# A change to a kernel

A Trainium2 kernel in raw Bass. Each change is traced through the code before it is run; then its result is given, and at the end why.

## The inputs

From the reference program:

~~~python
D_MODEL = 1024
BATCH = 1
SEQ = 256
DEPTH = 2
DEC_BATCH = 8
DEC_SEQ = 4
PAST_LEN = 1024
PAGE_SIZE = 128
N_HEADS = 8
N_KV = 2
HEAD_DIM = 64
GROUP = N_HEADS // N_KV
CMP_LEN = 32
CMP_STRIDE = 16
SEL_BLOCK = 64
N_SEL = 16
WINDOW = 512
Q_BLOCK = 128
ROPE_THETA = 10000.0
SSM_HEADS = 8
SSM_HEAD_DIM = 64
SSM_INNER = SSM_HEADS * SSM_HEAD_DIM
SSM_GROUPS = 2
SSM_STATE = 64
SSM_CONV = 4
SSM_CONV_DIM = SSM_INNER + 2 * SSM_GROUPS * SSM_STATE
SSM_CHUNK = 128
SC_DIM = 512
SC_WIDTH = 3
N_BRANCH = 3
BRANCH_DIM = 512
D_FF = 2816
N_EXPERTS = 8
TOP_K = 2
D_FF_EXPERT = 3584
N_DENSE = (DEPTH + 1) // 2
N_MOE = DEPTH // 2
EPS = 1e-6
NEG_INF = -1e30
FORCED_SCORE = 1e4
Q_DIM = N_HEADS * HEAD_DIM
KV_DIM = N_KV * HEAD_DIM
SPLITS = (Q_DIM, 6 * KV_DIM, 3 * N_HEADS, SSM_INNER, SSM_CONV_DIM, SSM_HEADS, SC_DIM, SC_DIM, SC_DIM, N_BRANCH * D_MODEL)
IN_DIM = sum(SPLITS)
kernel_name = 'nsa_ssd_shortconv_gated_hybrid_step'
~~~

The reference program's inputs, by name, type and shape:

~~~text
x_prompt: float32 [1, 256, 1024]
x_sample: float32 [8, 4, 1024]
cache_nsa_pages: float32 [2, 80, 128, 4, 2, 64]
cache_nsa_window: float32 [2, 8, 512, 2, 2, 64]
state_ssm: float32 [2, 8, 8, 64, 64]
state_ssm_conv: float32 [2, 8, 3, 768]
state_shortconv: float32 [2, 8, 2, 512]
page_table: int32 [8, 8]
norm_mix: float32 [2, 1024]
w_in: float32 [2, 1024, 7200]
q_norm: float32 [2, 64]
k_norm: float32 [2, 3, 64]
w_cmp: float32 [2, 2, 32, 64, 64]
ssm_conv_w: float32 [2, 4, 768]
ssm_conv_b: float32 [2, 768]
ssm_dt_bias: float32 [2, 8]
ssm_a_log: float32 [2, 8]
ssm_d: float32 [2, 8]
ssm_norm: float32 [2, 512]
sc_conv_w: float32 [2, 3, 512]
w_branch: float32 [2, 3, 512, 1024]
w_out: float32 [2, 1024, 1024]
norm_ffn: float32 [2, 1024]
ffn_w_gate: float32 [1, 1024, 2816]
ffn_w_up: float32 [1, 1024, 2816]
ffn_w_down: float32 [1, 2816, 1024]
moe_router: float32 [1, 1024, 8]
moe_w_gate: float32 [1, 8, 1024, 3584]
moe_w_up: float32 [1, 8, 1024, 3584]
moe_w_down: float32 [1, 8, 3584, 1024]
~~~

## The kernel

This version passes the check below. Parts that the changes do not touch are left out, as marked.

~~~python
import math
from contextlib import ExitStack
import numpy as np
import concourse.bass as bass
from concourse import mybir
D, DEPTH = 1024, 2
TP, NB, TD = 256, 8, 4
TS = NB * TD
T = TP + TS
PAST, PAGE, WIN = 1024, 128, 512
NPG = PAST // PAGE
NH, NKV, HD, GRP = 8, 2, 64, 4
STRIDE, NCS, NCP = 16, 63, 15
# ... lines 14 to 17 left out
P = 128
KD = D // P
HALF = NB // 2
# ... lines 21 to 35 stand in the diff
assert (MIX_BLOCKS % BPS, FFN_BLOCKS % BPS, EXP_BLOCKS % BPS, EXP_SLOTS % RING) == (0, 0, 0, 0)
TILES = [(0, 128), (128, 128), (256, 32)]
NCHUNK = 3
def constants():
# ... lines 40 to 57 left out
    pos = np.concatenate([np.arange(TP), PAST + np.tile(np.arange(TD), NB)]).astype(np.float32)
# ... lines 59 to 80 left out
    sb[:TS] = same
    c["same2"] = sb
# ... lines 83 to 89 stand in the diff
    for br in range(3):
        for r in range(GRP):
# ... lines 92 to 109 left out
XBCW = 3 + TP + NB * (3 + TD)
SCW = 2 + TP + NB * (2 + TD)
def build(nc, xT_in, consts, params, wstream, page_table, kc_pages, vc_pages, slc_pages, win_kT, win_v, win_rows,
# ... lines 113 to 115 left out
    V, A = nc.vector, nc.scalar
    with ExitStack() as ctx:
# ... lines 118 to 121 left out
        xT_ = sb("xT", KD * T)
        xn_ = sb("xn", KD * T)
        tmp_ = sb("tmp", KD * T)
# ... lines 125 to 128 left out
        pages = sb("pages", 3 * 4096)
# ... lines 130 to 133 left out
        REG = 12100
        reg = sb("phase_region", REG)
        ptab = sb("ptab", NB * NPG, i32)
        passes = sb("passes", 3 * 16, i32)
        def view(t, off, *dims):
            n = int(np.prod(dims))
            ap = t[:, off:off + n]
            if len(dims) == 2:
                ap = ap.rearrange("p (a b) -> p a b", b=dims[1])
            elif len(dims) == 3:
                ap = ap.rearrange("p (a b c) -> p a b c", b=dims[1], c=dims[2])
            elif len(dims) == 4:
                ap = ap.rearrange("p (a b c d) -> p a b c d", b=dims[1], c=dims[2], d=dims[3])
            return ap
        xT, xn, tmp = (view(t, 0, KD, T) for t in (xT_, xn_, tmp_))
        oN, oS, oC = (view(t, 0, 4, T) for t in (oN_, oS_, oC_))
        class Region:
            def __init__(self, at):
                self.at = at
            def __call__(self, *dims):
                ap = view(reg, self.at, *dims)
                self.at += int(np.prod(dims))
                assert self.at <= REG, self.at
                return ap
# ... lines 158 to 161 left out
        gates = ra(3, 24)
        small = ra(3, 32)
# ... lines 164 to 171 left out
        rp = Region(scratch)
# ... lines 173 to 175 left out
        rs_ = Region(scratch)
        qbd = rs_(NB, 32)
        vc = rs_(HALF, P)
# ... lines 179 to 181 left out
        PT_c = rs_(P)
        imp, drop, tie, m1 = rs_(NMID), rs_(NMID), rs_(NMID), rs_(4)
# ... lines 184 to 203 stand in the diff
        cp = rd(GRP * P)
        xdt = rd(SSMI)
        xtl = rd(SSMI)
        btok = rd(P)
        hT = rd(GRP, HD)
        acs = rd(2 * NH)
# ... lines 210 to 215 stand in the diff
        rm = Region(0)
# ... lines 217 to 231 left out
        def PR(l, name, i=0, n=1):
            a, _ = PAR_AT[name]
            a += l * N_PAR + i
            return par[:, a:a + n]
        def bc(ap, axis, n):
            a = ap.unsqueeze(axis)
            shape = list(a.shape)
            shape[axis] = n
            return a.to_broadcast(shape)
# ... lines 241 to 243 left out
        w_full = [sem(f"w_full{i}") for i in range(RING)]
        w_free = [sem(f"w_free{i}") for i in range(RING)]
        pg_full = [sem(f"pg_full{i}") for i in range(3)]
# ... lines 247 to 257 stand in the diff
        MOE_USES = 32
        assert MOE_USES % 8 == 0
        def filled(key, it=None):
            u = use_of[key]
            n = u // 8 + 1
            return bank_full[u % 8], n if it is None else it * (MOE_USES // 8) + n
        def released(key, it=None, back=0):
            u = use_of[key]
            n = u // 8 + 1 - back * (MOE_USES // 8)
            return bank_free[u % 8], n if it is None else it * (MOE_USES // 8) + n
        def bank_of(key):
            return psum[use_of[key] % 8]
        def free(key):
            return bank_free[use_of[key] % 8]
        DOWN = ((0, 3), (3, 3), (6, 2))
        FILLS = [(l, hf, what) for l in range(DEPTH) for hf in range(2) for what in ("kc", "vc", "slc0", "slc1", "win")]
# ... lines 274 to 278 left out
        def page_slot(f):
            return 4096 * fill_at[f][0]
# ... lines 281 to 283 left out
        def _(pe):
# ... lines 285 to 306 left out
            def product(key, n, rhs, width=T, w=wblock):
                ps, done = bank(key)
                for k in range(n):
                    wb, release = w()
                    mm = nc.tensor.matmul(ps[:, 0:width], wb, rhs(k), start=(k == 0), stop=(k == n - 1))
                    if release is not None:
                        mm.then_inc(release, 1)
                mm.then_inc(done, 1)
# ... lines 315 to 321 left out
            for l in range(DEPTH):
# ... lines 323 to 401 left out
                def unit_out(n):
# ... lines 403 to 414 left out
                    for r in range(GRP):
                        for kc in range(nkc):
                            v = vcp[0:w, g * HD:(g + 1) * HD] if br == 0 else vtok[:, kc, br, g * HD:(g + 1) * HD]
                            mm = nc.tensor.matmul(ps[:, r * HD:(r + 1) * HD], PT_p[0:w, kc, r * P:(r + 1) * P], v,
# ... lines 419 to 427 stand in the diff
                for qt in range(2):
# ... lines 429 to 433 left out
                for hf in range(2):
# ... lines 435 to 443 left out
                    for bi in range(HALF):
# ... lines 445 to 450 stand in the diff
                    ps, done = bank(("Tc", l, hf))
# ... lines 452 to 459 left out
                    for br, ncol in ((1, PAST), (2, WIN)):
# ... lines 461 to 480 left out
                        for bi in range(HALF):
# ... lines 482 to 487 stand in the diff
                            for i in range(4):
                                mm = nc.tensor.transpose(ps[:, i * P:(i + 1) * P], S_s[:, 512 * c + i * P:512 * c + (i + 1) * P], ident)
# ... lines 490 to 495 stand in the diff
                            for c in range(4 * nk):
                                nc.tensor.matmul(ps[32 * bi:32 * bi + 32, 0:P], PT_s[:, c, 32 * bi:32 * bi + 32],
# ... lines 498 to 502 left out
                    ps, done = bank(("oT", l, hf))
# ... lines 504 to 511 stand in the diff
                    up = C("upto0") if c < 2 else C("upto2", TS)
                    all_ = C("ones") if c < 2 else C("same2", TS)
                    pe.wait_ge(S["xbcc_ready"], l + 1)
# ... lines 515 to 616 left out
                mm = nc.tensor.matmul(o, C("before", n)[:, 0:n], mask[0:n, tt, :], start=(tt == 0), stop=True)
# ... lines 618 to 705 left out
            pe.wait_ge(*released(("dn", 2), n_pass - 1))
            to_slots("yt_last")
            pe.wait_ge(*released(("yt_last", 1), n_pass - 1))
            pe.wait_ge(*released(("sp", 2), n_pass - 1))
            scatter("sc_last")
# ... lines 711 to 732 stand in the diff
                for s in range(first, last):
                    pos = (PRE_SLOTS + s) % RING
                    sp.wait_ge(w_free[pos], i * (EXP_SLOTS // RING) + (PRE_SLOTS + s) // RING)
# ... lines 736 to 743 left out
            sp.wait_ge(S["x_ready"], 4)
            sp.dma_start(y_out, xT_[:, :]).then_inc(S["y_done"], 16)
# ... lines 746 to 791 stand in the diff
                    pool.dma_start(conv_out[l, :, t, 3:27].rearrange("p (b k) -> p b k", b=NB),
                                   xbcp[:, t, 3 + TP:].rearrange("p (b k) -> p b k", b=NB)[:, :, TD:TD + 3]).then_inc(S["cc_done"], 16)
                for t in range(4):
                    pool.dma_start(sc_out[l, :, t, 0:2], chp[:, t, TP:TP + 2]).then_inc(S["cc_done"], 16)
# ... lines 796 to 802 stand in the diff
                pool.wait_ge(S["y_ready"], l + 1)
# ... lines 804 to 812 stand in the diff
            chain, marks = [0], [0]
            def link(ins):
                chain[0] += 1
                ins.then_inc(S["act_chain"], 1)
                act.wait_ge(S["act_chain"], chain[0])
            def copy(out, in_):
                return A.activation(out, in_, ACT.Copy)
            def evac(key, out, cols, rows=P, name=None):
                act.wait_ge(*filled(key))
                ps = bank_of(key)
                src = ps[0:rows, 0:cols]
                if len(out.shape) == 3:
                    src = src.rearrange("p (a b) -> p a b", b=out.shape[2])
                copy(out, src).then_inc(free(key), 1)
            def signal(name):
                marks[0] += 1
                k = marks[0] % MARKS
                A.activation(mark[0:1, k:k + 1], eps[0:1, :], ACT.Copy).then_inc(S[name], 1)
            eps = C("eps")
            act.wait_ge(S["const_in"], 32)
            act.wait_ge(S["x_in"], 16)
            act.wait_ge(S["pool_zero"], 1)
            def rms(l, which):
                A.activation(tmp_[:, :], xT_[:, :], ACT.Square).then_inc(S["sq_ready"], 1)
                act.wait_ge(*filled(("ss", l, which)))
                ps = bank_of(("ss", l, which))
                A.activation(std[:, :], ps[:, 0:T], ACT.Sqrt, bias=eps, scale=1.0 / D).then_inc(free(("ss", l, which)), 1)
            for l in range(DEPTH):
# ... lines 841 to 871 left out
                copy(gB.rearrange("p a b c -> p (a b c)"), ps[:, 0:384]).then_inc(free(("gB", l)), 1)
                for kind, (o, op) in enumerate(((kcT, kcTp), (vcT, vcTp))):
                    evac(("cmp", l, 0, kind), o, HALF * NCS)
                    evac(("cmpp", l, kind), op[:, 0:NCP], NCP)
# ... lines 876 to 881 stand in the diff
                    act.wait_ge(S["smax"], 12 * l + n + 1)
                    for r in range(GRP):
# ... lines 884 to 889 stand in the diff
                    signal("pt_ready")
                for qt in range(2):
                    evac(("ot", l, qt), oN[:, :, qt * P:(qt + 1) * P], 512)
                for hf in range(2):
                    it = 2 * l + hf
                    if hf == 1:
# ... lines 896 to 898 left out
                        signal("vcT_ready")
                    evac(("vct", l, hf), vc[0:NCS, :, :], 512, NCS)
# ... lines 901 to 938 stand in the diff
                    n = TILES[c][1]
                    cc = NCHUNK * l + c
                    w = NH * n
                    act.wait_ge(S["tl_sub"], cc + 1)
                    A.activation(tail[0:n, :], tail[0:n, :], ACT.Exp).then_inc(S["tl_ready"], 1)
                    act.wait_ge(S["seg_ready"], cc + 1)
                    A.activation(eB[:, 0:w], eB[:, 0:w], ACT.Exp).then_inc(S["eb_ready"], 1)
                    A.activation(decay[0:n, 0:w], decay[0:n, 0:w], ACT.Exp).then_inc(S["dec_exp"], 1)
# ... lines 947 to 952 stand in the diff
                A.activation(std[:, :], ps[:, 0:T], ACT.Sqrt, bias=eps, scale=1.0 / SSMI).then_inc(free(("yss", l)), 1)
                act.wait_ge(S["mix_done"], l + 1)
                act.wait_ge(S["hs_done"], 16 * (l + 1))
                act.wait_ge(S["hp_done"], 16 * (l + 1))
# ... lines 957 to 1014 left out
        def _(dve):
            chain, marks = [0], [0]
            def link(ins):
                chain[0] += 1
                ins.then_inc(S["dve_chain"], 1)
                dve.wait_ge(S["dve_chain"], chain[0])
            def signal(name):
                marks[0] += 1
                k = MARKS + marks[0] % MARKS
                V.memset(mark[0:1, k:k + 1], 0.0).then_inc(S[name], 1)
            dve.wait_ge(S["const_in"], 32)
            dve.wait_ge(S["x_in"], 16)
            V.memset(std[:, :], 0.0)
            V.memset(reg[:, :], 0.0).then_inc(S["pool_zero"], 1)
            def rms(l, which, w):
                dve.wait_ge(*released(("ss", l, which)))
                link(V.reciprocal(std[:, :], std[:, :]))
                for k in range(KD):
                    last = V.scalar_tensor_tensor(xn[:, k, :], xT[:, k, :], PR(l, w, k), std[:, :], ALU.mult, ALU.mult)
                last.then_inc(S["xn_ready"], 1)
                dve.wait_ge(S["xn_ready"], 2 * l + which + 1)
            for l in range(DEPTH):
# ... lines 1037 to 1068 left out
                def unit_out(n):
# ... lines 1070 to 1079 left out
                    src = ps[:, 0:256].rearrange("p (r d) -> p r d", r=GRP)
                    dst = otok[:, qt, :, g, :]
                    out = dst if br == 0 else otmp
                    V.tensor_tensor(out, src, bc(coef, 2, HD), ALU.mult).then_inc(free(("O", l, n)), 1)
# ... lines 1084 to 1092 stand in the diff
                link(V.memset(qbd, 0.0))
                for g in range(NKV):
                    gd = slice(HD * g, HD * g + HD)
                    last = V.tensor_copy(qbd[gd, :, 16 * g:16 * g + 16].rearrange("p b (r t) -> p b r t", r=GRP),
                                         qkv[gd, 0:GRP, TP:T].rearrange("p r (b t) -> p b r t", b=NB))
                last.then_inc(S["qbd_ready"], 1)
                for hf in range(2):
                    it = 2 * l + hf
                    dve.wait_ge(*filled(("Sc", l, hf)))
                    ps = bank_of(("Sc", l, hf))
# ... lines 1103 to 1108 stand in the diff
                    dve.wait_ge(*filled(("imp", l, hf)))
                    ps = bank_of(("imp", l, hf))
                    V.tensor_reduce(imp, ps[:, 4:4 + 4 * NMID].rearrange("p (b k) -> p b k", k=4), AX.X, ALU.add)\
                        .then_inc(free(("imp", l, hf)), 1)
# ... lines 1113 to 1121 left out
                    for br, ncol in ((1, PAST), (2, WIN)):
# ... lines 1123 to 1132 left out
                        dve.wait_ge(*released(("Sn", l, hf, br)))
                        if br == 1:
                            mid = S_s[:, SEL:SEL * (NMID + 1)].rearrange("p (b k) -> p b k", k=SEL)
                            link(V.tensor_tensor(mid, mid, bc(drop, 2, SEL), ALU.add))
# ... lines 1137 to 1142 stand in the diff
                        ps = bank_of(("Os", l, hf, br))
                        V.tensor_scalar(orow[:, br, :], ps[:, 0:P], srs[:, br:br + 1], None, ALU.mult)\
                            .then_inc(free(("Os", l, hf, br)), 1)
                        dve.wait_ge(*released(("Os", l, hf, br)))
# ... lines 1147 to 1149 left out
                    for g in range(NKV):
                        gd = slice(HD * g, HD * g + HD)
                        acc = [osam[gd, k, :].rearrange("p (b r t) -> p b r t", b=HALF, r=GRP) for k in range(2)]
                        for br in range(3):
# ... lines 1154 to 1164 left out
                            if br == 2:
                                t0 = TP + 16 * hf
# ... lines 1167 to 1175 stand in the diff
                dve.wait_ge(S["sp_exp"], l + 1)
                link(V.tensor_scalar(sp_z, sp_e, 2.0, None, ALU.add))
# ... lines 1178 to 1183 left out
                link(V.scalar_tensor_tensor(sp_p, sp_p, 1.0, sp_z, ALU.add, ALU.mult))
                link(V.tensor_scalar(sp_v, sp_v, 0.0, None, ALU.max))
# ... lines 1186 to 1198 stand in the diff
                            pin, pout = src[:, j, k:k + TP], dst[:, j, 0:TP]
                            sin_ = src[:, j, pad + TP:].rearrange("p (b k) -> p b k", b=NB)[:, :, k:k + TD]
                            sout = dst[:, j, TP:T].rearrange("p (b k) -> p b k", b=NB)
                            wk = PR(l, w, k * tiles + j)
                            for a, o in ((pin, pout), (sin_, sout)):
                                if k == 0:
                                    last = V.tensor_scalar(o, a, wk, None, ALU.mult)
                                else:
                                    last = V.scalar_tensor_tensor(o, a, wk, o, ALU.mult, ALU.add)
                        link(last)
                    if bias:
                        for j in range(tiles):
                            last = V.tensor_scalar(dst[:, j, :], dst[:, j, :], PR(l, bias, j), None, ALU.add)
# ... lines 1212 to 1237 stand in the diff
                    w = NH * n
# ... lines 1239 to 1241 left out
                    V.tensor_tensor(d3, bc(up, 1, NH), bc(dta[0:n, c, :], 2, n), ALU.mult).then_inc(S["dD_ready"], 1)
# ... lines 1243 to 1246 left out
                    V.tensor_tensor(tail[0:n, :], acs[0:n, NH:], acs[0:n, 0:NH], ALU.subtract).then_inc(S["tl_sub"], 1)
# ... lines 1248 to 1254 left out
                    V.tensor_tensor(d3, d3, bc(mk, 1, NH), ALU.add).then_inc(S["seg_ready"], 1)
# ... lines 1256 to 1281 left out
                    if c == 2:
                        dve.wait_ge(S["btok_ready"], cc + 1)
                        V.tensor_tensor(bm[0:n, :, :], bc(btok[0:n, :], 1, NB), bc(C("in_batch", TS), 2, P), ALU.mult)\
                            .then_inc(S["bm_ready"], 1)
                    dve.wait_ge(S["xbcc_ready"], l + 1)
                    for g in range(NKV):
# ... lines 1288 to 1296 stand in the diff
                        for g in range(NKV):
                            gd = slice(HD * g, HD * g + HD)
                            new = ps[gd, 0:256].rearrange("p (h d) -> p h d", h=GRP)
                            if c == 0:
                                last = V.tensor_copy(hT[gd, :, :], new)
                            else:
                                e3 = eB[gd, 0:w].rearrange("p (h t) -> p h t", h=NH)[:, 4 * g:4 * g + 4, n - 1]
                                link(V.tensor_tensor(hT[gd, :, :], hT[gd, :, :], bc(e3, 2, HD), ALU.mult))
                                last = V.tensor_tensor(hT[gd, :, :], hT[gd, :, :], new, ALU.add)
# ... lines 1306 to 1308 left out
                    else:
                        dve.wait_ge(*filled(("hsd", l, 0)))
                        for g in range(NKV):
                            gd = slice(HD * g, HD * g + HD)
                            e4 = eB[gd, 0:w].rearrange("p (h b t) -> p h b t", h=NH, b=NB)[:, 4 * g:4 * g + 4, :, TD - 1]
                            last = V.tensor_tensor(hs[gd, :, :, :], hs[gd, :, :, :],
                                                   bc(e4.rearrange("p h b -> p b h"), 3, HD), ALU.mult)
                        link(last)
                        for b2 in range(NB // 2):
                            dve.wait_ge(*filled(("hsd", l, b2)))
                            ps = bank_of(("hsd", l, b2))
                            hv = hs[:, 2 * b2:2 * b2 + 2, :, :]
# ... lines 1321 to 1327 stand in the diff
                    last = V.scalar_tensor_tensor(oS[:, j, :], oS[:, j, :], PR(l, "ssm_norm", j), std[:, :], ALU.mult, ALU.mult)
                last.then_inc(S["oS_ready"], 1)
# ... lines 1330 to 1382 left out
            V.tensor_tensor(mask, rs1, rs2, ALU.add).then_inc(S["cnt_ready"], 1)
            V.tensor_tensor(re, rm2, rm1, ALU.subtract).then_inc(S["re_sub"], 1)
# ... lines 1385 to 1407 left out
            link(V.tensor_tensor(le, bc(en3, 1, 16), bc(C("iota")[:, 0:16], 2, NE), ALU.is_le))
# ... lines 1409 to 1412 left out
            link(V.tensor_tensor(tabf[:, 16:32], C("iota")[:, 0:16], tabf[:, 16:32], ALU.subtract))
# ... lines 1414 to 1416 left out
            V.tensor_copy(passes[0:1, :], tabf[0:1, :]).then_inc(S["table_ready"], 1)
# ... lines 1418 to 1455 left out
def blocks(w):
    K, N = w.shape
    return w.reshape(K // P, P, N // P, P).transpose(2, 0, 1, 3)
def head_tiles(cols):
    return cols.reshape(NKV, GRP, HD).transpose(1, 0, 2).reshape(-1)
def weight_stream(a):
    out = np.empty((N_SLOTS * BPS, P, P), np.float32)
    at = 0
    def put(b):
        nonlocal at
        b = b.reshape(-1, P, P)
        out[at:at + len(b)] = b
        at += len(b)
    for l in range(DEPTH):
# ... lines 1470 to 1475 left out
        cm = np.zeros((2, 32, P, P), np.float32)
# ... lines 1477 to 1488 stand in the diff
        for m in range(KD):
# ... lines 1490 to 1504 left out
    def put(l, name, v):
        at, n = PAR_AT[name]
        out[:, l, at:at + n] = v.reshape(P, n)
# ... lines 1508 to 1517 left out
        put(l, "dt_bias", np.tile(a["ssm_dt_bias"][l], (P, 1)))
# ... lines 1519 to 1544 left out
    n_pool = pg.shape[1]
# ... lines 1546 to 1549 left out
    win = a["cache_nsa_window"].reshape(DEPTH, NB, WIN, 2, P)
# ... lines 1551 to 1584 left out
    return tuple(np.ascontiguousarray(v) for v in (
        y[:TP].reshape(1, TP, D), y[TP:].reshape(NB, TD, D), nsa_p, nsa_s, win_p, win_s, ssm_p, ssm_s,
        conv_p, conv_s, sc_p, sc_s))
~~~

## The check

Each version is built for the chip and then run in the instruction-level simulator with its race detector on. The run must end, and the outputs must be finite and agree with the reference within bounds. A version can fail by a data race, a semaphore race, a deadlock, NaN or inf, wrong values, a read of memory that it has not written, or a refusal by the build. The simulator fills memory that was never written with NaN and refuses most reads of bytes that still belong to an earlier tile. The race detector takes semaphore waits and drains, with what follows from them, as order. Queue order serves between TensorE's matmuls and transposes, except in the row-tile case below; on another engine it does not order a compute instruction's write after an earlier compute instruction's read, whatever the distance. It also counts as data races, when nothing orders them, two engines on one PSUM bank and 32-partition quadrant, reads included; two matmuls from different row tiles of one tiling mode into one bank and quadrant; and two Pool instructions in which different Q7 cores both read or both write the same 16 partitions, the cores being counted from each operand's start partition. A wait on an engine's compute instruction covers its earlier compute instructions. Most reads of SBUF or PSUM bytes last written under another tensor's name are refused, padding included.

## Change 1, to the kernel above

~~~diff
--- before.py
+++ after.py
@@ -21,15 +21,19 @@
 BPS = 16
 RING = 6
 MARKS = 32
-CAP = 96
+CAP = 128
 MAX_PASSES = NE + 2 * (TP + NB * TD) // (CAP + 1)
 SLOTF = BPS * P
-NQKV, NREST = 10, 22
+NQKV = 10
+REST = ([("x", j) for j in range(6)] + [("z", j) for j in range(4)] + [(k, j) for j in range(4) for k in "ch"]
+        + [("b", j) for j in range(4)])
+NREST, REST1 = len(REST), 12 + 5
 NCMPB = 64
 MIX_BLOCKS = NQKV * KD + 2 * NCMPB + NREST * KD + 3 * KD * KD + 12 * KD + KD * KD
 NFD, NFE = FF // P, FE // P
 FFN_BLOCKS = NFD * 3 * KD
 EXP_BLOCKS = NFE * 3 * KD
+LAYER_SLOT = [0, (MIX_BLOCKS + FFN_BLOCKS) // BPS]
 PRE_SLOTS = (2 * MIX_BLOCKS + FFN_BLOCKS) // BPS
 EXP_SLOTS = EXP_BLOCKS // BPS
 N_SLOTS = PRE_SLOTS + NE * EXP_SLOTS
@@ -83,7 +87,7 @@
     bc = np.zeros((P, NB), np.float32)
     bc[:TS] = tb[:, None] == np.arange(NB)[None, :]
     c["in_batch"] = bc
-    c["iota"] = np.broadcast_to(np.arange(T, dtype=np.float32), (P, T))
+    c["iota"] = np.broadcast_to(np.arange(3 * CAP, dtype=np.float32), (P, 3 * CAP))
     c["before"] = (i[:, None] < i[None, :]).astype(np.float32)
     c["exp_rank"] = np.broadcast_to(NE - np.arange(NE, dtype=np.float32), (P, NE))
     sel = np.zeros((P, 12, P), np.float32)
@@ -184,20 +188,22 @@
         orow = rs_(3, P)
         smx, ssm, srs = rs_(4), rs_(4), rs_(4)
         osam = rs_(2, HALF * 16)
+        rt_ = Region(REG - 2 * T - 4 * SCW - 4 * NB * 2 - 6 * NB * 3)
+        assert rt_.at >= max(rp.at, rs_.at)
+        scc = rt_(2, T)
+        chp = rt_(4, SCW)
+        sc_st = rt_(4, NB * 2)
+        cv_st = rt_(6, NB * 3)
+        xbcp = view(tmp_, 0, 6, XBCW)
         rb = Region(0)
         dt = rb(3, NH)
         dta = rb(3, NH)
         sp_v, sp_e, sp_z, sp_q, sp_p = (rb(3, NH) for _ in range(5))
         ea = rb(NH)
-        xbcp = rb(6, XBCW)
         xbcc = rb(6, T)
-        zs = rb(4, T)
         b_scratch = rb.at
         rc = Region(b_scratch)
-        scc = rc(4, T)
-        chp = rc(4, SCW)
-        sc_st = rc(4, NB * 2)
-        cv_st = rc(6, NB * 3)
+        sconv = rc(4, T)
         rd = Region(b_scratch)
         decay = rd(1024)
         eB = rd(1024)
@@ -210,6 +216,7 @@
         tail = rd(NH)
         hs = rd(NB, GRP, HD)
         bm = rd(NB, P)
+        assert max(rc.at, rd.at) <= REG - 2 * T - 4 * SCW - 4 * NB * 2 - 6 * NB * 3
         rf = Region(0)
         h = rf(NFD, T)
         gs_ = rf(6, T)
@@ -247,11 +254,11 @@
         names = ("const_in x_in ptab_in sq_ready xn_ready x_ready small_ready gates_ready qkv_ready qksq_ready "
                  "rq_ready qk_normed qk_ready vtok_ready vcT_ready vc_ready smax exp_ready pt_ready otok_ready "
                  "qbd_ready scmax sc_exp pc_ready ptc_ready ssmax ss_exp pts_ready orow_ready gT_ready attn_done "
-                 "xbc_ready st_in xbcc_raw xbcc_ready scc_ready cols_ready spa sp_exp ea_ready dD_ready eb_ready "
-                 "seg_ready dec_exp dec_ready tl_sub tl_ready cp_ready xdt_ready btok_ready h_ready bm_ready "
-                 "y_ready ysq_ready oS_ready mix_done gate_sig merged_ready silu_ready cnt_ready pick_ready "
-                 "table_ready zero_ready re_sub re_exp kv_done hp_done hs_done cc_done win_done dve_chain "
-                 "act_chain pool_zero y_done oC_ready scb_ready sc_conv hs_in").split()
+                 "st_in xbcc_raw xbcc_ready cols_ready spa sp_exp ea_ready dD_ready eb_ready seg_ready dec_exp "
+                 "dec_ready tl_sub tl_ready cp_ready xdt_ready btok_ready h_ready bm_ready y_ready ysq_ready "
+                 "oS_ready mix_done gate_sig merged_ready silu_ready cnt_ready pick_ready table_ready zero_ready "
+                 "re_sub re_exp kv_done hp_done hs_done cc_done win_done dve_chain act_chain pool_zero y_done "
+                 "oC_ready hs_in").split()
         S = {n: sem(n) for n in names}
         use_of = {}
         moe_base = [0]
@@ -419,9 +426,12 @@
                                                   start=(kc == 0), stop=(kc == nkc - 1))
                     mm.then_inc(done, 1)
                 pe.wait_ge(S["vc_ready"], 3 * l + 1)
+                def rest(i):
+                    product(("rest", l, i), KD, lambda k: xn[:, k, :])
                 for n in range(13):
                     if n < 12:
                         unit_scores(n)
+                        rest(n)
                     if n > 0:
                         unit_out(n - 1)
                 pe.wait_ge(S["otok_ready"], l + 1)
@@ -445,6 +455,7 @@
                         mm = nc.tensor.matmul(ps[32 * bi:32 * bi + 32, 0:NCS], qbd[:, hf * HALF + bi, :], kcT[:, bi, :],
                                               start=True, stop=True)
                     mm.then_inc(done, 1)
+                    rest(12 + 5 * hf)
                     pe.wait_ge(S["pc_ready"], it + 1)
                     ps, done = bank(("imp", l, hf))
                     nc.tensor.matmul(ps[:, 0:NCS], C("group_sum"), S_c[:, 0:NCS], start=True, stop=True).then_inc(done, 1)
@@ -482,6 +493,7 @@
                             mm = nc.tensor.matmul(ps[32 * bi:32 * bi + 32, 0:TS], qbd[:, hf * HALF + bi, :],
                                                   qkv[:, 4 + br, TP:T], start=True, stop=True)
                         mm.then_inc(done, 1)
+                        rest(12 + 5 * hf + 2 * br - 1)
                         pe.wait_ge(S["ss_exp"], 2 * it + br)
                         for c in range(nk):
                             ps, done = bank(("Ts", l, hf, br, c))
@@ -490,6 +502,7 @@
                             mm.then_inc(done, 1)
                         ps, done = bank(("Tn", l, hf, br))
                         nc.tensor.transpose(ps[0:TS, 0:P], S_s[:, ncol:ncol + TS], ident).then_inc(done, 1)
+                        rest(12 + 5 * hf + 2 * br)
                         pe.wait_ge(S["pts_ready"], 2 * it + br)
                         ps, done = bank(("Os", l, hf, br))
                         for bi in range(HALF):
@@ -504,8 +517,6 @@
                     for br in range(3):
                         mm = nc.tensor.transpose(ps[:, br * P:(br + 1) * P], orow[:, br, :], ident)
                     mm.then_inc(done, 1)
-                for i in range(NQKV, NQKV + NREST):
-                    product(("in", l, i), KD, lambda k: xn[:, k, :])
                 for c in range(NCHUNK):
                     t0, n = TILES[c]
                     cc = NCHUNK * l + c
@@ -711,22 +722,65 @@
         @block.sync
         def _(sp):
             sp.dma_start(cst[:, :], consts).then_inc(S["const_in"], 16)
+            sp.dma_start(xT_[:, :], xT_in).then_inc(S["x_in"], 16)
             sp.dma_start(par[:, :], params).then_inc(S["const_in"], 16)
-            sp.dma_start(xT_[:, :], xT_in).then_inc(S["x_in"], 16)
+            sp.dma_start(ptab[0:1, :], page_table).then_inc(S["ptab_in"], 16)
+            n_pool = kc_pages.shape[0] // DEPTH
             def load(pos, index):
                 sp.dma_start(wring[:, pos * SLOTF:(pos + 1) * SLOTF],
                              wstream[index, :, :].rearrange("a p n -> (a p) n")).then_inc(w_full[pos], 16)
             for s in range(RING):
                 load(s, bass.ds(s, 1))
             known = PRE_SLOTS + RING
-            rounds = (known - RING) // RING
-            with sp.Fori(0, rounds) as i:
-                for s in range(RING):
-                    sp.wait_ge(w_free[s], i + 1)
-                    load(s, bass.ds(i * RING + (RING + s), 1))
-            for s in range(RING * (rounds + 1), known):
-                sp.wait_ge(w_free[s % RING], s // RING)
-                load(s % RING, bass.ds(s, 1))
+            def weights(a, b):
+                rounds = (b - a) // RING
+                if rounds > 1:
+                    with sp.Fori(0, rounds) as i:
+                        for j in range(RING):
+                            pos = (a + j) % RING
+                            sp.wait_ge(w_free[pos], i + (a + j) // RING)
+                            load(pos, bass.ds(i * RING + (a + j), 1))
+                    a += rounds * RING
+                for s in range(a, b):
+                    sp.wait_ge(w_free[s % RING], s // RING)
+                    load(s % RING, bass.ds(s, 1))
+            def fill(f):
+                l, hf, what = f
+                idx = FILLS.index(f)
+                pos = idx % 3
+                at = page_slot(f)
+                if idx >= 3:
+                    pl, phf, pw = FILLS[idx - 3]
+                    last = {"kc": ("cmp", pl, phf, 0) if phf else ("cmpp", pl, 0), "vc": ("cmp", pl, phf, 1) if phf else ("cmpp", pl, 1),
+                            "slc0": ("Os", pl, phf, 1), "slc1": ("Os", pl, phf, 1), "win": ("Os", pl, phf, 2)}[pw]
+                    sp.wait_ge(*filled(last))
+                if what == "win":
+                    sp.dma_start(view(pages, at, HALF, WIN),
+                                 win_kT[l, :, hf * HALF:(hf + 1) * HALF, :]).then_inc(pg_full[pos], 16)
+                    for bi in range(HALF):
+                        sp.dma_start(view(pages, at + 2048 + bi * 512, 4, P),
+                                     win_v[l, hf * HALF + bi]).then_inc(pg_full[pos], 16)
+                    return
+                src, width, b0, nb = {"kc": (kc_pages, P, 0, HALF), "vc": (vc_pages, P, 0, HALF),
+                                      "slc0": (slc_pages, 2 * P, 0, 2), "slc1": (slc_pages, 2 * P, 2, 2)}[what]
+                first = (hf * HALF + b0) * NPG
+                with sp.Fori(0, nb * NPG) as i:
+                    page = sp.value_load(ptab[0:1, bass.ds(i + first, 1)], min_val=0, max_val=n_pool - 1)
+                    sp.dma_start(pages[:, bass.ds(i * width + at, width)],
+                                 src[bass.ds(page + l * n_pool, 1), :, :].rearrange("a p n -> (a p) n")).then_inc(pg_full[pos], 16)
+            at_slot = [(13, 3), (14, 4), (20, 5), (20, 6), (21, 7), (25, 8), (26, 9), (30, 10), (30, 11), (30, 12)]
+            sp.wait_ge(S["ptab_in"], 16)
+            for f in FILLS[0:3]:
+                fill(f)
+            sent = RING
+            for l in range(DEPTH):
+                for slot, k in at_slot:
+                    k += 10 * l
+                    if k < len(FILLS):
+                        weights(sent, LAYER_SLOT[l] + slot)
+                        sent = LAYER_SLOT[l] + slot
+                        fill(FILLS[k])
+            weights(sent, known)
             sp.wait_ge(S["table_ready"], 1)
             n_pass = sp.value_load(passes[0:1, 32:33], min_val=NE, max_val=MAX_PASSES)
             def pass_slots(i, ex, first, last):
@@ -746,46 +800,12 @@
             sp.wait_ge(S["y_done"], 16)
         @block.gpsimd
         def _(pool):
-            pool.dma_start(ptab[0:1, :], page_table).then_inc(S["ptab_in"], 16)
-            pool.wait_ge(S["ptab_in"], 16)
-            n_pool = kc_pages.shape[0] // DEPTH
-            def fill(f):
-                l, hf, what = f
-                idx = FILLS.index(f)
-                pos = idx % 3
-                at = page_slot(f)
-                if idx >= 3:
-                    pl, phf, pw = FILLS[idx - 3]
-                    last = {"kc": ("cmp", pl, phf, 0) if phf else ("cmpp", pl, 0), "vc": ("cmp", pl, phf, 1) if phf else ("cmpp", pl, 1),
-                            "slc0": ("Os", pl, phf, 1), "slc1": ("Os", pl, phf, 1), "win": ("Os", pl, phf, 2)}[pw]
-                    pool.wait_ge(*filled(last))
-                if what == "win":
-                    pool.dma_start(view(pages, at, HALF, WIN),
-                                   win_kT[l, :, hf * HALF:(hf + 1) * HALF, :]).then_inc(pg_full[pos], 16)
-                    for bi in range(HALF):
-                        pool.dma_start(view(pages, at + 2048 + bi * 512, 4, P),
-                                       win_v[l, hf * HALF + bi]).then_inc(pg_full[pos], 16)
-                    return
-                src, width, b0, nb = {"kc": (kc_pages, P, 0, HALF), "vc": (vc_pages, P, 0, HALF),
-                                      "slc0": (slc_pages, 2 * P, 0, 2), "slc1": (slc_pages, 2 * P, 2, 2)}[what]
-                first = (hf * HALF + b0) * NPG
-                with pool.Fori(0, nb * NPG) as i:
-                    page = pool.value_load(ptab[0:1, bass.ds(i + first, 1)], min_val=0, max_val=n_pool - 1)
-                    pool.dma_start(pages[:, bass.ds(i * width + at, width)],
-                                   src[bass.ds(page + l * n_pool, 1), :, :].rearrange("a p n -> (a p) n")).then_inc(pg_full[pos], 16)
-            for f in FILLS[0:3]:
-                fill(f)
-            nout = 0
             for l in range(DEPTH):
+                pool.dma_start(sc_st, sc_in[l]).then_inc(S["st_in"], 16)
+                pool.dma_start(cv_st, conv_in[l]).then_inc(S["st_in"], 16)
                 pool.dma_start(win_out[l], win_rows[l, :, TD:, :]).then_inc(S["win_done"], 16)
                 pool.wait_ge(S["qk_ready"], l + 1)
                 pool.dma_start(kv_out[l], qkv[:, 4:10, :]).then_inc(S["kv_done"], 16)
-                for f in FILLS[3:10] if l == 0 else FILLS[13:20]:
-                    fill(f)
-                pool.wait_ge(S["kv_done"], 16 * (l + 1))
-                pool.wait_ge(S["attn_done"], l + 1)
-                pool.dma_start(sc_st, sc_in[l]).then_inc(S["st_in"], 16)
-                pool.dma_start(cv_st, conv_in[l]).then_inc(S["st_in"], 16)
                 pool.wait_ge(S["cols_ready"], l + 1)
                 for t in range(6):
                     pool.dma_start(conv_out[l, :, t, 0:3], xbcp[:, t, TP:TP + 3]).then_inc(S["cc_done"], 16)
@@ -796,7 +816,7 @@
                     pool.dma_start(sc_out[l, :, t, 2:18].rearrange("p (b k) -> p b k", b=NB),
                                    chp[:, t, 2 + TP:].rearrange("p (b k) -> p b k", b=NB)[:, :, TD:TD + 2]).then_inc(S["cc_done"], 16)
                 pool.wait_ge(S["cc_done"], 320 * (l + 1))
-                pool.wait_ge(S["sc_conv"], l + 1)
+                pool.wait_ge(S["oC_ready"], l + 1)
                 pool.dma_start(hs, ssm_in[l]).then_inc(S["hs_in"], 16)
                 pool.wait_ge(S["h_ready"], 2 * l + 2)
                 pool.dma_start(ssm_p_out[l], hT).then_inc(S["hp_done"], 16)
@@ -804,9 +824,6 @@
                 pool.dma_start(ssm_s_out[l], hs).then_inc(S["hs_done"], 16)
                 pool.wait_ge(S["hp_done"], 16 * (l + 1))
                 pool.wait_ge(S["hs_done"], 16 * (l + 1))
-                if l == 0:
-                    for f in FILLS[10:13]:
-                        fill(f)
             pool.wait_ge(S["win_done"], 32)
         @block.scalar
         def _(act):
@@ -876,6 +893,26 @@
                     signal("vcT_ready")
                 evac(("vcp", l), vcp[0:NCP, :], P, NCP)
                 signal("vc_ready")
+                def rest(i):
+                    kind, j = REST[i]
+                    if kind == "h":
+                        return
+                    key = ("rest", l, i)
+                    act.wait_ge(*filled(key))
+                    ps = bank_of(key)
+                    if kind == "x":
+                        copy(xbcp[:, j, 3:3 + TP], ps[:, 0:TP])
+                        copy(xbcp[:, j, 3 + TP:].rearrange("p (b k) -> p b k", b=NB)[:, :, 3:],
+                             ps[:, TP:T].rearrange("p (b k) -> p b k", b=NB)).then_inc(free(key), 1)
+                    elif kind == "z":
+                        A.activation(oS[:, j, :], ps[:, 0:T], ACT.Silu).then_inc(free(key), 1)
+                    elif kind == "c":
+                        if j >= 2:
+                            act.wait_ge(*released(("rest", l, REST.index(("h", j - 2)))))
+                        copy(scc[:, j % 2, :], ps[:, 0:T]).then_inc(free(key), 1)
+                    else:
+                        copy(oC[:, j, :], ps[:, 0:T]).then_inc(free(key), 1)
+                rest(0)
                 for n, (g, qt, br) in enumerate(UNITS):
                     w = NCP if br == 0 else P * (qt + 1)
                     s = S_p[n % 2][:, 0:GRP * w].rearrange("p (r k) -> p r k", r=GRP)
@@ -884,6 +921,8 @@
                         e = A.activation(s[:, r, :], s[:, r, :], ACT.Exp, bias=mx[:, n % 2, r:r + 1],
                                          accum_out=ssum[:, n % 2, r:r + 1])
                     e.then_inc(S["exp_ready"], 1)
+                    if n < 11:
+                        rest(n + 1)
                     rows = min(w, P)
                     for kc in range(1 if br == 0 else qt + 1):
                         evac(("T", l, n, kc), PT_p[0:rows, kc, :], 512, rows)
@@ -901,38 +940,24 @@
                     signal("vc_ready")
                     act.wait_ge(S["scmax"], it + 1)
                     A.activation(S_c[:, 0:NCS], S_c[:, 0:NCS], ACT.Exp, bias=smx[:, 0:1], accum_out=ssm[:, 0:1]).then_inc(S["sc_exp"], 1)
+                    rest(12 + 5 * hf)
                     evac(("Tc", l, hf), PT_c[0:NCS, :], P, NCS)
                     signal("ptc_ready")
                     for br, ncol in ((1, PAST), (2, WIN)):
                         act.wait_ge(S["ssmax"], 2 * it + br)
                         A.activation(S_s[:, 0:ncol + TS], S_s[:, 0:ncol + TS], ACT.Exp, bias=smx[:, br:br + 1],
                                      accum_out=ssm[:, br:br + 1]).then_inc(S["ss_exp"], 1)
+                        rest(12 + 5 * hf + 2 * br - 1)
                         for c in range(ncol // 512):
                             evac(("Ts", l, hf, br, c), PT_s[:, 4 * c:4 * c + 4, :], 512)
                         evac(("Tn", l, hf, br), PT_s[0:TS, 8, :], P, TS)
                         signal("pts_ready")
+                        rest(12 + 5 * hf + 2 * br)
                 act.wait_ge(S["attn_done"], l + 1)
                 act.wait_ge(S["kv_done"], 16 * (l + 1))
                 A.activation(ea, PR(l, "a_log", 0, NH), ACT.Exp).then_inc(S["ea_ready"], 1)
                 act.wait_ge(S["spa"], l + 1)
                 A.activation(sp_e, sp_e, ACT.Exp, scale=-1.0).then_inc(S["sp_exp"], 1)
-                for j in range(6):
-                    act.wait_ge(*filled(("in", l, 10 + j)))
-                    ps = bank_of(("in", l, 10 + j))
-                    copy(xbcp[:, j, 3:3 + TP], ps[:, 0:TP])
-                    copy(xbcp[:, j, 3 + TP:].rearrange("p (b k) -> p b k", b=NB)[:, :, 3:],
-                         ps[:, TP:T].rearrange("p (b k) -> p b k", b=NB)).then_inc(free(("in", l, 10 + j)), 1)
-                signal("xbc_ready")
-                for j in range(4):
-                    act.wait_ge(*filled(("in", l, 16 + j)))
-                    ps = bank_of(("in", l, 16 + j))
-                    A.activation(zs[:, j, :], ps[:, 0:T], ACT.Silu).then_inc(free(("in", l, 16 + j)), 1)
-                for j in range(4):
-                    evac(("in", l, 20 + j), scc[:, j, :], T)
-                signal("scc_ready")
-                for j in range(4):
-                    evac(("in", l, 28 + j), oC[:, j, :], T)
-                signal("scb_ready")
                 act.wait_ge(S["xbcc_raw"], l + 1)
                 A.activation(xbcc, xbcc, ACT.Silu).then_inc(S["xbcc_ready"], 1)
                 for c in range(NCHUNK):
@@ -947,6 +972,7 @@
                     evac(("btok", cc), btok[0:n, :], P, n)
                     signal("btok_ready")
                 act.wait_ge(S["y_ready"], l + 1)
+                act.wait_ge(S["cc_done"], 320 * (l + 1))
                 A.activation(tmp[:, 0:4, :], oS, ACT.Square).then_inc(S["ysq_ready"], 1)
                 act.wait_ge(*filled(("yss", l)))
                 ps = bank_of(("yss", l))
@@ -1084,9 +1110,33 @@
                     if br:
                         dve.wait_ge(*released(("O", l, n)))
                         link(V.tensor_tensor(dst, dst, otmp, ALU.add))
+                def rest(i):
+                    kind, j = REST[i]
+                    if kind != "h":
+                        return
+                    key = ("rest", l, i)
+                    dve.wait_ge(*released(("rest", l, i - 1)))
+                    dve.wait_ge(*filled(key))
+                    ps = bank_of(key)
+                    V.tensor_tensor(chp[:, j, 2:2 + TP], ps[:, 0:TP], scc[:, j % 2, 0:TP], ALU.mult)
+                    V.tensor_tensor(chp[:, j, 2 + TP:].rearrange("p (b k) -> p b k", b=NB)[:, :, 2:],
+                                    ps[:, TP:T].rearrange("p (b k) -> p b k", b=NB),
+                                    scc[:, j % 2, TP:T].rearrange("p (b k) -> p b k", b=NB), ALU.mult)\
+                        .then_inc(free(key), 1)
+                dve.wait_ge(S["st_in"], 32 * (l + 1))
+                V.memset(xbcp[:, :, 0:3], 0.0)
+                V.memset(chp[:, :, 0:2], 0.0)
+                for j in range(6):
+                    V.tensor_copy(xbcp[:, j, 3 + TP:].rearrange("p (b k) -> p b k", b=NB)[:, :, 0:3],
+                                  cv_st[:, j, :].rearrange("p (b k) -> p b k", b=NB))
+                for j in range(4):
+                    last = V.tensor_copy(chp[:, j, 2 + TP:].rearrange("p (b k) -> p b k", b=NB)[:, :, 0:2],
+                                         sc_st[:, j, :].rearrange("p (b k) -> p b k", b=NB))
+                link(last)
                 for n in range(13):
                     if n < 12:
                         unit_softmax(n)
+                        rest(n)
                     if n > 0:
                         unit_out(n - 1)
                 signal("otok_ready")
@@ -1103,6 +1153,7 @@
                     V.tensor_scalar(S_c[:, 0:NCS], ps[:, 0:NCS], HD ** -0.5, None, ALU.mult).then_inc(free(("Sc", l, hf)), 1)
                     dve.wait_ge(*released(("Sc", l, hf)))
                     V.tensor_reduce(smx[:, 0:1], S_c[:, 0:NCS], AX.X, ALU.max, negate=True).then_inc(S["scmax"], 1)
+                    rest(12 + 5 * hf)
                     dve.wait_ge(S["sc_exp"], it + 1)
                     link(V.reciprocal(srs[:, 0:1], ssm[:, 0:1]))
                     V.tensor_scalar(S_c[:, 0:NCS], S_c[:, 0:NCS], srs[:, 0:1], None, ALU.mult).then_inc(S["pc_ready"], 1)
@@ -1137,6 +1188,8 @@
                         else:
                             link(V.tensor_tensor(S_s[:, 0:TD], S_s[:, 0:TD], C("win_mask"), ALU.add))
                         V.tensor_reduce(smx[:, br:br + 1], S_s[:, 0:ncol + TS], AX.X, ALU.max, negate=True).then_inc(S["ssmax"], 1)
+                        rest(12 + 5 * hf + 2 * br - 1)
+                        rest(12 + 5 * hf + 2 * br)
                         dve.wait_ge(S["ss_exp"], 2 * it + br)
                         link(V.reciprocal(srs[:, br:br + 1], ssm[:, br:br + 1]))
                         dve.wait_ge(*filled(("Os", l, hf, br)))
@@ -1167,9 +1220,7 @@
                                 link(V.tensor_tensor(oN[gd, :, t0:t0 + 16].rearrange("p r (b t) -> p b r t", b=HALF),
                                                      acc[0], acc[1], ALU.add))
                 dve.wait_ge(S["kv_done"], 16 * (l + 1))
-                link(V.tensor_tensor(tmp_[:, 0:24].rearrange("p (a b) -> p a b", a=3), small[:, :, 24:32],
-                                     bc(PR(l, "dt_bias", 0, NH), 1, 3), ALU.add))
-                V.tensor_copy(sp_v, tmp_[:, 0:24].rearrange("p (a b) -> p a b", a=3)).then_inc(S["attn_done"], 1)
+                V.tensor_tensor(sp_v, small[:, :, 24:32], bc(PR(l, "dt_bias", 0, NH), 1, 3), ALU.add).then_inc(S["attn_done"], 1)
                 dve.wait_ge(S["attn_done"], l + 1)
                 link(V.tensor_scalar(sp_e, sp_v, -1.0, None, ALU.mult))
                 V.tensor_tensor(sp_e, sp_e, sp_v, ALU.max).then_inc(S["spa"], 1)
@@ -1186,13 +1237,8 @@
                 link(V.scalar_tensor_tensor(dt, sp_p, 2.0, sp_v, ALU.mult, ALU.add))
                 dve.wait_ge(S["ea_ready"], l + 1)
                 link(V.scalar_tensor_tensor(dta, dt, -1.0, bc(ea, 1, 3), ALU.mult, ALU.mult))
-                dve.wait_ge(S["xbc_ready"], l + 1)
-                dve.wait_ge(S["st_in"], 32 * (l + 1))
-                link(V.memset(xbcp[:, :, 0:3], 0.0))
-                for j in range(6):
-                    last = V.tensor_copy(xbcp[:, j, 3 + TP:].rearrange("p (b k) -> p b k", b=NB)[:, :, 0:3],
-                                         cv_st[:, j, :].rearrange("p (b k) -> p b k", b=NB))
-                link(last)
+                dve.wait_ge(*released(("rest", l, NREST - 1)))
+                signal("cols_ready")
                 def conv(src, dst, pad, width, tiles, w, bias):
                     for k in range(width):
                         for j in range(tiles):
@@ -1212,26 +1258,9 @@
                         link(last)
                 conv(xbcp, xbcc, 3, 4, 6, "conv_w", "conv_b")
                 signal("xbcc_raw")
-                dve.wait_ge(S["scc_ready"], l + 1)
-                link(V.memset(chp[:, :, 0:2], 0.0))
-                for j in range(4):
-                    V.tensor_copy(chp[:, j, 2 + TP:].rearrange("p (b k) -> p b k", b=NB)[:, :, 0:2],
-                                  sc_st[:, j, :].rearrange("p (b k) -> p b k", b=NB))
-                    dve.wait_ge(*filled(("in", l, 24 + j)))
-                    ps = bank_of(("in", l, 24 + j))
-                    V.tensor_tensor(chp[:, j, 2:2 + TP], ps[:, 0:TP], scc[:, j, 0:TP], ALU.mult)
-                    V.tensor_tensor(chp[:, j, 2 + TP:].rearrange("p (b k) -> p b k", b=NB)[:, :, 2:],
-                                    ps[:, TP:T].rearrange("p (b k) -> p b k", b=NB),
-                                    scc[:, j, TP:T].rearrange("p (b k) -> p b k", b=NB), ALU.mult)\
-                        .then_inc(free(("in", l, 24 + j)), 1)
-                dve.wait_ge(*released(("in", l, 27)))
-                signal("cols_ready")
-                conv(chp, scc, 2, 3, 4, "sc_w", None)
-                dve.wait_ge(S["scb_ready"], l + 1)
-                V.tensor_tensor(oC, oC, scc, ALU.mult).then_inc(S["oC_ready"], 1)
+                conv(chp, sconv, 2, 3, 4, "sc_w", None)
+                V.tensor_tensor(oC, oC, sconv, ALU.mult).then_inc(S["oC_ready"], 1)
                 dve.wait_ge(S["oC_ready"], l + 1)
-                dve.wait_ge(S["cc_done"], 320 * (l + 1))
-                signal("sc_conv")
                 for c in range(NCHUNK):
                     t0, n = TILES[c]
                     cc = NCHUNK * l + c
@@ -1288,9 +1317,10 @@
                         dve.wait_ge(*filled(("y", cc, g)))
                         ps = bank_of(("y", cc, g))
                         for j in range(2):
-                            last = V.scalar_tensor_tensor(oS[:, 2 * g + j, t0:t0 + n], xbcc[:, 2 * g + j, t0:t0 + n],
+                            last = V.scalar_tensor_tensor(xbcc[:, 2 * g + j, t0:t0 + n], xbcc[:, 2 * g + j, t0:t0 + n],
                                                           PR(l, "ssm_d", 2 * g + j), ps[:, j * n:(j + 1) * n], ALU.mult, ALU.add)
                         last.then_inc(free(("y", cc, g)), 1)
+                        dve.wait_ge(*released(("y", cc, g)))
                     if c < 2:
                         dve.wait_ge(*filled(("hd", cc)))
                         ps = bank_of(("hd", cc))
@@ -1321,7 +1351,7 @@
                             V.tensor_tensor(hv, hv, ps[:, 0:512].rearrange("p (b h d) -> p b h d", b=2, h=GRP), ALU.add)\
                                 .then_inc(free(("hsd", l, b2)), 1)
                         dve.wait_ge(*released(("hsd", l, 3)))
-                V.tensor_tensor(oS, oS, zs, ALU.mult).then_inc(S["y_ready"], 1)
+                V.tensor_tensor(oS, oS, xbcc[:, 0:4, :], ALU.mult).then_inc(S["y_ready"], 1)
                 dve.wait_ge(*released(("yss", l)))
                 link(V.reciprocal(std[:, :], std[:, :]))
                 for j in range(4):
@@ -1477,12 +1507,11 @@
         for g in range(NKV):
             cm[:, :, g * HD:(g + 1) * HD, g * HD:(g + 1) * HD] = a["w_cmp"][l]
         put(cm)
+        kinds = {"x": w[:, 1816:2584], "z": w[:, 1304:1816], "c": w[:, 3104:3616], "h": w[:, 3616:4128], "b": w[:, 2592:3104]}
+        rest = [blocks(kinds[kind][:, j * P:(j + 1) * P]) for kind, j in REST]
+        put(np.stack(rest[:REST1]))
         put(cm)
-        put(blocks(w[:, 1816:2584]))
-        put(blocks(w[:, 1304:1816]))
-        put(blocks(w[:, 3104:3616]))
-        put(blocks(w[:, 3616:4128]))
-        put(blocks(w[:, 2592:3104]))
+        put(np.stack(rest[REST1:]))
         mg = blocks(w[:, 4128:]).reshape(3, KD, KD, P, P)
         wb = a["w_branch"][l]
         br = np.stack([blocks(wb[0][head_tiles(np.arange(512))]), blocks(wb[1]), blocks(wb[2])])
~~~

### Trace

1. Hunks in order.
- Constants: CAP 96 to 128; REST lists 22 tiles (x0-5, z0-3, c/h alternating, b0-3), REST1 = 17; LAYER_SLOT added; `iota` 384 wide.
- Regions: scc (2 slots), chp, sc_st and cv_st move to `rt_`, the tail of `reg`; xbcp moves onto `tmp_`; zs goes; sconv is new.
- Semaphores xbc_ready, scc_ready, scb_ready and sc_conv go.
- PE: `rest(i)` products are spread through attention under keys ("rest", l, i); the old loop goes.
- SP: x_in earlier, page table and page fills taken over from Pool, interleaved with weight slots.
- Pool: fills removed; sc_st and cv_st loads moved to the head of each layer; the waits before them removed.
- ACT: `rest` evacuations; z goes through Silu into oS; a cc_done wait before the Square into tmp.
- DVE: `rest` for "h", history copies moved early, sp_v written directly, y kept in xbcc.
- Host: the weight order follows REST.

2. Weight order. PE uses qkv, first cm, rest 0..11 in units, 12..16 in hf 0, second cm, rest 17..21 in hf 1. The host puts cm, `rest[:REST1]`, cm, `rest[REST1:]` with REST1 = 17. These agree.

3. Can SP hang between slots and fills? Blocks: qkv 80 (slots 0-4), cm 64 (slots 5-8), rest 0..16 in blocks 144-279 (slots 9 to mid 17), cm in 280-343, rest 17..21 in 344-383 (to slot 23).
- Fill 3 waits for the first kc product, in slots 5-6, with slots below 13 already issued.
- Fill 5 waits for ("Os",0,0,1), which comes after rest 14, at block 256, slot 16; slots below 20 are issued.
- Fill 7 waits for ("Os",0,0,2), after rest 16, slot 17; slots below 21 are issued.
- Fill 10 waits for ("Os",0,1,1), after rest 19, by slot 22; slots below 30 are issued.
- In reverse, slot 25 needs slot 19 freed, which needs cmp of hf 1; fills 5 and 6 are out by then. Slot 29 needs slot 23 freed, that is the first `gate` product, after rest 21 and the hf 1 win fill 9, which is out.
No cycle appears.

4. Do the three engines meet on `rest` in a consistent order? c0 is index 10, h0 is 11, c1 12, h1 13, c2 14, h2 15, c3 16, h3 17. ACT runs rest 0, then rest(n+1) after exp n, before evacuating T(n); PE issues rest(n+1) before `unit_out(n)`. DVE takes h0 after softmax 11 and waits for c0, released by ACT at n = 9. For hf 0, DVE's rest(13) waits for rest 12, which ACT does after sc_exp, already fed by scmax. ACT's c2 waits for h0 and c3 for h1, both earlier. h3 waits for c3, which ACT evacuates after hf 0's second pts_ready. No cycle in the printed lines.

5. Is the two-slot scc safe? c2 overwrites slot 0 after `released(("rest", l, REST.index(("h", j - 2))))`, which is DVE's increment on the last read of slot 0. The wait orders the write after the read.

6. xbcp on tmp_: 6 × 315 = 1890 of 2304 columns, so it fits. The later Square into tmp waits for `cc_done` 320 × (l+1), so Pool's stores have read xbcp, and for y_ready, which follows DVE's conv reads. The old dt_bias sum in tmp_ is gone, so it cannot clobber xbcp. Other attention-time uses of tmp_ are in lines left out.

7. Now the new tail: 576 + 1224 + 64 + 144 = 2008 floats, so `rt_` starts at 10092 of REG = 12100. sc_st is at 11892-11955 and cv_st at 11956-12099. Both are slices of `reg`, since `Region.__call__` returns `view(reg, self.at, *dims)`.

8. Who else writes those bytes early? DVE does, after its two input waits: `V.memset(reg[:, :], 0.0).then_inc(S["pool_zero"], 1)`. That covers all 12100 columns, 11892-12099 included.

9. Who orders Pool's DMAs against it? Pool's stream now opens with `pool.dma_start(sc_st, sc_in[l])` and `pool.dma_start(cv_st, conv_in[l])` at l = 0. The hunk shows the head of the function whole, and no wait stands in front. ACT does wait for pool_zero (`act.wait_ge(S["pool_zero"], 1)`); Pool does not. DVE before the memset waits only for const_in 32 and x_in 16, which SP's DMAs raise, so nothing of Pool's is waited for there. The later `dve.wait_ge(S["st_in"], 32 * (l + 1))` comes after the memset and orders only the reads.

10. Did removed code carry the order? Formerly these loads followed `pool.wait_ge(S["qk_ready"], l + 1)` and `pool.wait_ge(S["attn_done"], l + 1)`. attn_done is raised by DVE long after the memset. Both now come after the loads or are gone. So the memset and two DMA writes touch the same SBUF bytes with no semaphore path between them. The Trainium skill's architecture page says engines run in parallel and synchronise only through semaphores, so unsynchronised access to the same memory is a real hazard. Here it is a write against a write. If the memset lands last, the decode conv histories become zero, which would also give wrong values.

11. Layer 1's early load follows hp_done and hs_done of layer 0, and overlaps the layer 0 merge and FFN. Whether `rm` reaches 11892 is in lines left out; h and gs_ end at 8064. It is not needed for the verdict.

12. Remaining places. `hs` is loaded after oC_ready, once DVE has finished reading sconv, which shares the scratch. The final product `oS * xbcc` reads z from ACT, covered by DVE's wait for rest 21. In-place xbcc y tiles are followed by a released wait. `ptab_in` is raised and waited for on SP before value_load. These raise no further fault.

13. Weighing: the unordered Pool DMAs against DVE's memset exist on every schedule and at the very start of the run, ahead of any value comparison. The forecast is a data race on sc_st and cv_st in `phase_region`; wrong values would be only a consequence.

Verdict before the run: it fails with a data race (chance of passing: 5 in 100).

### Result

The version failed with a data race.

~~~text
RaceCondition: Single-core race (core 0)
WRITE(phase_region) without proper synchronization with prior op WRITE(phase_region) that updates st_in to 16, but this WRITE only waited on st_in >= 0. The prior op is SDMA packets on SWDGE queue 0 (qPoolDynamic) engines 0,1,2,3,4,5,6,7,8,9,10,11,12,13,14,15 (#0 on engine 0).
Prior Instruction I-6804 :  PL DMACopy out=[dt.float32@phase_region_set+11892:[[12100, 128], [1, 64]]] in=[dt.float32@in_sc_in_set:[[64, 128], [1, 64]]] queue=qPoolDynamic mode=Copy oob_is_err=True cce_op=AluOpType.bypass single_packet=False ant_dge_precooked=False  update:S[st_in]+=16
Current Instruction I-7823 : DVE Memset out=[dt.float32@phase_region_set:[[12100, 128], [1, 12100]]] mode=Const constant=0  update:S[pool_zero]++1
~~~

## Trying a fix

Steps 9 and 10 found this fault: the message's prior op is Pool's `sc_st` load (`I-6804`, st_in to 16), the current one DVE's `reg` memset (`I-7823`). Pool must wait for `pool_zero` before both loads; at its stream's head, one wait serves both layers.

~~~diff
--- before.py
+++ after.py
@@ -801,4 +801,5 @@
         @block.gpsimd
         def _(pool):
+            pool.wait_ge(S["pool_zero"], 1)
             for l in range(DEPTH):
                 pool.dma_start(sc_st, sc_in[l]).then_inc(S["st_in"], 16)
~~~

The memset's own increment reaches 1 before Pool issues either load, so both writes follow it. DVE waits beforehand only for `const_in` and `x_in`, raised by SP, so no cycle forms, and `pool_zero` rises once. What may still show is a fault hidden so far: layer 1's early loads against a left-out region that reaches column 11892, or a left-out use of `tmp_` over `xbcp`. The printed lines show neither, so passing is likelier. Chance of passing: 77 in 100.

The patched version passed the check.

The run raised no race report in the simulator for these inputs; the patched version was not run on a chip. The patch cures the fault and keeps the early loads and the new slot order. It gives up the overlap of layer 0's loads and first `win_out` copy with the memset. The memset could instead stop at column 10092, where `rt_` starts; `rt_.at` itself stands at `REG` once the four views are taken. No run tested that, and whether left-out lines need the zeros above that column is not printed. The forecast's remaining doubts were conjecture about left-out lines.

## Why change 1 failed

The deciding rule, from the message and the Trainium skill's architecture page, is that writes to the same bytes by two engines need a semaphore between them.

In the passing kernel the loads stood behind `pool.wait_ge(S["attn_done"], l + 1)`, which DVE raises long after the memset.

The fault could also show on a chip: a memset takes one cycle per element, about 12.6 µs here, and a late one would zero the loaded histories (not run).

The trace in hindsight. The forecast was right, and by the real cause. Steps 7 to 10 decided it, and they hold. The sums 2008, 10092, 1890 and 8064 and the slot counts of step 3 recount correctly.

Steps 6 and 11 name left-out lines and leave those doubts open. The patched version keeps the new slot order and the early loads, so its pass settles, for the simulator only, the hang doubts of steps 3 and 4 and the overlap doubts of steps 6 and 11.

To carry over. When a DMA load is hoisted past waits in its queue, list every earlier read and write of its destination under any view, start-up memsets of the whole buffer included. Then find the path of semaphore waits that still orders the load after each of them.
